# A change to a kernel

A Trainium2 kernel in raw Bass. Each change is traced through the code before it is run; then its result is given, and at the end why.

## The inputs

From the reference program:

~~~python
D_MODEL = 2048
BATCH = 1
SEQ = 256
DEPTH = 2
CHUNK = 64
N_META = 16
Q_BLOCK = 128
N_MIXERS = 4
NORM_EPS = 1e-6
LN_EPS = 1e-5
SWA_HEADS = 32
SWA_KV_HEADS = 8
SWA_GROUP = SWA_HEADS // SWA_KV_HEADS
SWA_HEAD_DIM = D_MODEL // SWA_HEADS
SWA_WINDOW = 128
SWA_WINDOW_CHUNKS = SWA_WINDOW // CHUNK
DIFF_HEAD_DIM = 128
DIFF_HEADS = D_MODEL // (2 * DIFF_HEAD_DIM)
CONV_WIDTH = 31
MLA_HEADS = 16
MLA_Q_RANK = 512
MLA_KV_RANK = 512
MLA_NOPE_DIM = 128
MLA_ROPE_DIM = 64
MLA_V_DIM = 128
ROPE_THETA = 10000.0
D_FF = 4 * D_MODEL
N_SWA_LAYERS = (DEPTH + N_MIXERS - 1) // N_MIXERS
N_DIFF_LAYERS = (DEPTH + N_MIXERS - 2) // N_MIXERS
N_CONV_LAYERS = (DEPTH + N_MIXERS - 3) // N_MIXERS
N_MLA_LAYERS = (DEPTH + N_MIXERS - 4) // N_MIXERS
kernel_name = "hybrid_chunk_causal_interleaved_trunk"
~~~

The reference program's inputs, by name, type and shape:

~~~text
x: float32 [1, 256, 2048]
meta_tokens: float32 [16, 2048]
mix_pre_g: float32 [2, 2048]
mix_post_g: float32 [2, 2048]
ffn_pre_g: float32 [2, 2048]
ffn_post_g: float32 [2, 2048]
swa_w_in: float32 [1, 2048, 3072]
swa_sinks: float32 [1, 32]
swa_w_out: float32 [1, 2048, 2048]
diff_w_in: float32 [1, 2048, 6144]
diff_lam_q1: float32 [1, 128]
diff_lam_k1: float32 [1, 128]
diff_lam_q2: float32 [1, 128]
diff_lam_k2: float32 [1, 128]
diff_subln_g: float32 [1, 256]
diff_w_out: float32 [1, 2048, 2048]
conv_w_pw1: float32 [0, 2048, 4096]
conv_b_pw1: float32 [0, 4096]
conv_w_dw: float32 [0, 31, 2048]
conv_b_dw: float32 [0, 2048]
conv_ln_g: float32 [0, 2048]
conv_ln_b: float32 [0, 2048]
conv_w_pw2: float32 [0, 2048, 2048]
conv_b_pw2: float32 [0, 2048]
mla_w_in: float32 [0, 2048, 1088]
mla_q_norm_g: float32 [0, 512]
mla_kv_norm_g: float32 [0, 512]
mla_w_uq: float32 [0, 512, 3072]
mla_w_ukv: float32 [0, 512, 4096]
mla_w_out: float32 [0, 2048, 2048]
ffn_w1: float32 [2, 2048, 8192]
ffn_w2: float32 [2, 8192, 2048]
~~~

## The kernel

This version passes the check below. Parts that the changes do not touch are left out, as marked.

~~~python
from contextlib import ExitStack, contextmanager
import math
import numpy as np
import concourse.bass as bass
from concourse import mybir
from concourse.alu_op_type import AluOpType as ALU
F32 = mybir.dt.float32
F32R = mybir.dt.float32r
ACT = mybir.ActivationFunctionType
AX = mybir.AxisListType
P = 128
D = 2048
SEQ = 256
META = 16
L = META + SEQ
KC = D // P
# ... lines 17 to 21 left out
UNITS = 4
UK = KC // UNITS
GW = 256
GT = GW // P
SWA_DH = 64
SWA_KV = 8
SWA_PAIRS = SWA_KV // 2
KV_GROUPS = 2 * SWA_KV * SWA_DH // GW
META_PAD = 32
SWA_WIN = 2 * CHUNK
SWA_KEYS = META + SWA_WIN
DIFF_HEADS = 8
PANEL = D // GW
BLOCKS = D_FF // D
G_SWA = 0
G_SWA_Q = G_SWA + KV_GROUPS
G_WOUT0 = G_SWA_Q + PANEL
G_FFN0 = G_WOUT0 + PANEL
G_DIFF = G_FFN0 + 2 * PANEL * BLOCKS
G_WOUT1 = G_DIFF + 3 * DIFF_HEADS
G_FFN1 = G_WOUT1 + PANEL
GROUPS = G_FFN1 + 2 * PANEL * BLOCKS
LAMBDA_INIT = 0.8 - 0.6 * math.exp(-0.3)
GAIN_LOADS = 4
SMALL_LOADS = 4 + 1 + 1
MIX_PRE, MIX_POST, FFN_PRE, FFN_POST = range(4)
ATT0, ATT1, AUX, STAT = 4, 5, 6, 7
SWA_N = [META + CHUNK] + [SWA_KEYS] * 3
SWA_OFF = [0, 80, 224, 368]
DIFF_N = [META + CHUNK * (c + 1) for c in range(NQ)]
DIFF_BANK = [ATT0, ATT1, ATT1, ATT0]
DIFF_OFF = [0, 0, DIFF_N[1], DIFF_N[0]]
# ... lines 54 to 59 stand in the diff
BY_CHUNK = [(g, s) for s in range(UNITS) for g in range(2)]
# ... lines 61 to 67 stand in the diff
    def __init__(self, eng, sem):
        self.eng, self.sem, self.value, self.marks = eng, sem, 0, 0
    def mark(self, instruction):
        instruction.then_inc(self.sem, 1)
        self.value = self.value + 1
        self.marks += 1
    def wait(self):
        self.eng.wait_ge(self.sem, self.value)
    @contextmanager
    def turns(self, i, count, per):
        before, marks = self.value, self.marks
        self.value = before + i * per
        yield
        assert self.marks - marks == per, (self.marks - marks, per)
        self.value, self.marks = before + count * per, marks + count * per
def trunk(nc, a, out):
    ctx = ExitStack()
    with ctx:
        def sb(name, shape, dt=F32):
            return ctx.enter_context(nc.sbuf_tensor(name, shape, dt))
        def sem(name):
            return ctx.enter_context(nc.semaphore(name))
        ps = ctx.enter_context(nc.psum_tensor("ps", [P, 8, 512], F32))
        raw = sb("raw", [P, UNITS, UK, GW])
        w_hi = sb("w_hi", [P, UNITS, UK, GW], F32R)
        w_lo = sb("w_lo", [P, UNITS, UK, GW], F32R)
        h = sb("h", [P, KC, L])
        x_hi = sb("x_hi", [P, KC, L], F32R)
        x_lo = sb("x_lo", [P, KC, L], F32R)
        y = sb("y", [P, KC, L])
        z_hi = sb("z_hi", [P, KC, L], F32R)
        z_lo = sb("z_lo", [P, KC, L], F32R)
# ... lines 100 to 118 left out
        sink = sb("sink", [P, KC])
        sink_rows = sb("sink_rows", [P, 2 * KC])
# ... lines 121 to 151 left out
        inv = sb("inv", [P, 2, NQ])
        table = sb("table", [P, 2])
        eps = sb("eps", [P, 2])
        mq = sb("mq", [P, 7])
        coef = sb("coef", [P, NQ, CHUNK])
        pt_win = sb("pt_win", [P, 2, 512])
        pt_meta = sb("pt_meta", [META, SEQ])
        pt_keys = sb("pt_keys", [P, 2, P])
        pt_mq = sb("pt_mq", [P, P])
        def v_tiles(j):
            return (relu, sq)[j // 2][:, j % 2, :]
        v_first = sq_sum[:, :, :].rearrange("p m t -> p (m t)")[:, 0:SWA_PAIRS * P]
        meta_rows = [pt_win[0:META, :, :].rearrange("p t k -> p (t k)"), kv[0:META, 0:D // 2]]
        def swa_o(t, e):
            return ps[0:SWA_DH, ATT0 + t, :].rearrange("p (c e r) -> p c e r", c=NQ, e=2)[:, :, e, :]
        def swa_z(z, e, tile):
            return z[CHUNK * e:CHUNK * (e + 1), tile, META:L].rearrange("p o (c r) -> p (o c) r", c=NQ)
        def meta_o(e):
            return ps[0:SWA_DH, STAT, 2 * P:3 * P].rearrange("p (g e t r) -> p g e t r", g=2, e=2, t=2)[:, :, e, :, :]
        def meta_z(z, e, tiles):
            return z[CHUNK * e:CHUNK * (e + 1), tiles, 0:META].rearrange("p (g t) r -> p g t r", g=2)
        o_norm = sq[:, :, 0:SEQ]
        o_sq = relu[:, :, 0:SEQ]
        o_inv = rpost[:, 0:SEQ]
        landed = [sem(f"landed{s}") for s in range(UNITS)]
        gains_in = sem("gains_in")
        small_in = sem("small_in")
        rows_in = [sem(f"rows_in{i}") for i in range(4)]
# ... lines 180 to 185 stand in the diff
        lo_ready = sem("lo_ready")
        units_used = sem("units_used")
        tile_done = sem("tile_done")
        drained = sem("drained")
        vec = sem("vec")
        sca = sem("sca")
        eps_ready = sem("eps_ready")
        cols_done = sem("cols_done")
        sinks_ready = sem("sinks_ready")
        cols_ready = sem("cols_ready")
        lam_ready = sem("lam_ready")
        turned = sem("turned")
        y_scaled = sem("y_scaled")
        h_ready = sem("h_ready")
        x_hi_ready = sem("x_hi_ready")
        x_ready = sem("x_ready")
        h_sq_ready = sem("h_sq_ready")
        summed = sem("summed")
        pre_sum_ready = sem("pre_sum_ready")
        pre_stat = sem("pre_stat")
        pre_std = sem("pre_std")
        y_ready = sem("y_ready")
        y_sq_ready = sem("y_sq_ready")
        y_gained = sem("y_gained")
        y_sum_ready = sem("y_sum_ready")
        post_stat = sem("post_stat")
        post_std = sem("post_std")
        relu_ready = sem("relu_ready")
# ... lines 214 to 266 left out
        A = slice(0, L)
        @block.sync
        def _(sp):
            def load_unit(u, src, s):
                slot = u % UNITS if isinstance(u, int) else s
                if not isinstance(u, int) or u >= UNITS:
                    sp.wait_ge(lo_ready, u - UNITS + 1)
                sp.dma_start(raw[:, slot], src[:, UK * s:UK * (s + 1)]).then_inc(landed[slot], 16)
# ... lines 275 to 277 left out
            def load_two(G, srcs, order):
                for i, (g, s) in enumerate(order):
                    if G == G_SWA and i <= UNITS:
                        load_rows(i) if i < UNITS else small_loads()
                    load_unit(UNITS * G + i, srcs[g], s)
            def small_loads():
# ... lines 284 to 286 left out
                sp.dma_start(sink_rows[:, :], a["swa_sinks"].broadcast_to([P, 2 * KC])).then_inc(small_in, 16)
# ... lines 288 to 297 left out
            load_two(G_SWA, [swa_cols(D), swa_cols(D + GW)], BY_CHUNK)
            load(G_SWA + 2, swa_cols(D + 2 * GW))
            load(G_SWA + 3, swa_cols(D + 3 * GW))
# ... lines 301 to 307 left out
            def mlp(G, layer):
                w1 = a["ffn_w1"][layer].rearrange("(k p) n -> p k n", p=P)
                w2 = a["ffn_w2"][layer].rearrange("(b k p) n -> p (b k) n", p=P, b=BLOCKS)
                panel(G, w1, 0, BY_CHUNK)
                panel(G + PANEL, w2[:, 0:KC, :])
                with sp.Fori(1, BLOCKS) as b:
                    panel(G + 2 * PANEL * b, w1, b * D)
                    panel(G + 2 * PANEL * b + PANEL, w2[:, bass.ds(b * KC, KC), :])
            panel(G_WOUT0, a["swa_w_out"][0].rearrange("(k p) n -> p k n", p=P), 0, LATE_LAST)
            mlp(G_FFN0, 0)
# ... lines 318 to 320 left out
            load_two(G_DIFF, [diff_cols(2, 0), diff_cols(1, 0)], BY_CHUNK)
            with sp.Fori(0, DIFF_HEADS - 1) as hd:
                load(G_DIFF + 2 + 3 * hd, diff_cols(0, hd))
                load(G_DIFF + 3 + 3 * hd, diff_cols(2, hd + 1))
                load(G_DIFF + 4 + 3 * hd, diff_cols(1, hd + 1))
            load(G_DIFF + 2 + 3 * (DIFF_HEADS - 1), diff_cols(0, DIFF_HEADS - 1))
            panel(G_WOUT1, a["diff_w_out"][0].rearrange("(k p) n -> p k n", p=P), 0, LATE_LAST)
            mlp(G_FFN1, 1)
# ... lines 329 to 335 left out
        def _(pool):
# ... lines 337 to 346 left out
            pool.affine_select(out=fold[:, :], in_=fold[:, :], compare_op=ALU.not_equal, fill=1.0,
                               base=-CHUNK, pattern=[[-1, CHUNK]], channel_multiplier=1).then_inc(consts, 1)
            pool.memset(q[:, :], 0.0).then_inc(zeroed, 1)
            pool.memset(q_meta[:, :], 0.0).then_inc(zeroed, 1)
            pool.memset(p_win[:, :, 0, META + CHUNK:], 0.0).then_inc(zeroed, 1)
            pool.memset(p_keys[:, :, :, :], 0.0).then_inc(zeroed, 1)
            pool.memset(pt_mq[:, :], 0.0).then_inc(zeroed, 1)
            def h_sum(B):
                pool.wait_ge(h_sq_ready, KC * B + 2)
                pool.tensor_tensor(pre_sum[:, :], y[:, 0, :], y[:, 1, :], ALU.add).then_inc(summed, 1)
                for c in range(2, KC):
                    pool.wait_ge(h_sq_ready, KC * B + c + 1)
                    pool.wait_ge(summed, (KC - 1) * B + c - 1)
                    pool.tensor_tensor(pre_sum[:, :], pre_sum[:, :], y[:, c, :], ALU.add).then_inc(summed, 1)
                pool.wait_ge(summed, (KC - 1) * (B + 1))
                pool.sem_inc(pre_sum_ready, 1)
            h_sum(0)
            def pair_v(j):
                pool.tensor_tensor(vz, v_meta[:, bass.ds(P * j, P)].unsqueeze(1).broadcast_to([P, NQ, P]),
                                   chunk_rows[:, :].unsqueeze(2).broadcast_to([P, NQ, P]), ALU.mult
                                   ).then_inc(pair_v_ready, 1)
                pool.tensor_copy(vw, v_wins[:, bass.ds(3 * P * j, 3 * P)]).then_inc(pair_v_ready, 1)
            pool.wait_ge(v_ready, 1)
            pair_v(0)
            pool.wait_ge(v_ready, SWA_PAIRS)
            with pool.Fori(1, SWA_PAIRS) as j:
                pool.wait_ge(pv_done, 4 * j)
                pool.sem_inc(pair_begun, 1)
# ... lines 375 to 384 stand in the diff
                pool.tensor_tensor(h[:, c0:c1, X], h[:, c0:c1, X], y[:, c0:c1, X], ALU.add).then_inc(h_pool_ready, c1 - c0)
        @block.tensor
        def _(pe):
            def last_unit(G, hi, lo, tok):
                n, s = tok.stop - tok.start, UNITS - 1
                pe.wait_ge(lo_ready, UNITS * G + s + 1)
                for m in range(GT):
                    acc, cols = ps[:, 2 + m, 0:n], slice(P * m, P * (m + 1))
                    for kk in range(UK):
                        c = UK * s + kk
                        pe.matmul(acc, w_hi[:, s, kk, cols], hi[:, c, tok], start=False, stop=False)
                        pe.matmul(acc, w_hi[:, s, kk, cols], lo[:, c, tok], start=False, stop=False)
                        last = pe.matmul(acc, w_lo[:, s, kk, cols], hi[:, c, tok], start=False, stop=(c == KC - 1))
                    last.then_inc(units_used if m == GT - 1 else tile_done, 1)
            def unit(u, slot, G, s, parity, hi, lo, tok, ready=None, ready_lo=None):
                n = tok.stop - tok.start
                if s == 0 and (not isinstance(G, int) or G > 1):
                    pe.wait_ge(drained, G - 1)
                pe.wait_ge(lo_ready, u + 1)
                for kk in range(UK):
                    c = UK * s + kk
                    if ready:
                        ready(c)
                    for m in range(GT):
                        acc, cols = ps[:, 2 * parity + m, 0:n], slice(P * m, P * (m + 1))
                        pe.matmul(acc, w_lo[:, slot, kk, cols], hi[:, c, tok], start=(c == 0), stop=False)
                        pe.matmul(acc, w_hi[:, slot, kk, cols], hi[:, c, tok], start=False, stop=False)
                    if ready_lo:
                        ready_lo(c)
                    for m in range(GT):
                        acc, cols = ps[:, 2 * parity + m, 0:n], slice(P * m, P * (m + 1))
                        last = pe.matmul(acc, w_hi[:, slot, kk, cols], lo[:, c, tok], start=False,
                                         stop=(c == KC - 1))
                last.then_inc(units_used, 1)
            def group(G, parity, hi, lo, tok, ready=None, at=None):
                for s in range(UNITS):
                    unit(UNITS * G + s, s, G, s, parity, hi, lo, tok, ready)
                    for work in (at or {}).get(s, ()):
                        work()
            def two_groups(G, order, hi, lo, tok, ready, at=None, ready_lo=None):
                for i, (g, s) in enumerate(order):
# ... lines 426 to 434 stand in the diff
                          stop=True).then_inc(pre_stat, 1)
            def post_stat_sum(p, tok, ended):
                n = tok.stop - tok.start
                if not ended:
                    pe.wait_ge(y_sum_ready, (PANEL - 1) * (p + 1))
                for m in range(GT):
                    if ended:
                        pe.wait_ge(y_sq_ready, Y_STEPS * p + PANEL + m)
                    src = sq if ended else sq_sum
                    last = pe.matmul(ps[:, STAT, 0:n], ones[:, :], src[:, m, tok], start=(m == 0 and not ended),
                                     stop=(m == GT - 1 and ended))
                if ended:
                    last.then_inc(post_stat, 1)
            pe.wait_ge(consts, 6)
            def x_turn(chunks):
                for c in chunks:
                    half, c_half = c // (KC // 2), c % (KC // 2)
                    if c % 4 == 0:
                        pe.wait_ge(rows_in[c // 4], 16 * (2 if c_half else 3))
                    if c >= 4:
                        pe.wait_ge(h_ready, c - 3)
                    b = 4 + c % 4
                    pe.transpose(ps[:, b, 0:META], meta_rows[half][:, P * c_half:P * (c_half + 1)],
                                 ident[0:META, 0:META])
                    for r in range(2):
                        last = pe.transpose(ps[:, b, META + P * r:META + P * (r + 1)],
                                            rows[:, r, P * c:P * (c + 1)], ident[:, :])
                    last.then_inc(turned, 1)
            def lambda_turn():
                pe.wait_ge(small_in, 16 * SMALL_LOADS)
                pe.wait_ge(h_ready, KC)
                pe.transpose(ps[:, ATT1, 0:6], lam_rows[:, :], ident[0:6, 0:6]).then_inc(cols_done, 1)
            def lambda_sums():
                pe.wait_ge(cols_ready, 3)
                pe.wait_ge(h_ready, KC)
                pe.matmul(ps[:, ATT0, 0:2], ones[:, :], lam_prod[:, :], start=True, stop=True).then_inc(cols_done, 1)
# ... lines 471 to 477 stand in the diff
                for w in range(3):
                    t0 = META + CHUNK * w
                    pe.transpose(ps[:, ATT0 + j, P * w:P * (w + 1)], src[:, t0:t0 + P], ident[:, :])
                last = pe.transpose(ps[:, ATT0 + j, 3 * P:4 * P], v_first[:, P * j:P * (j + 1)], ident[:, :])
                last.then_inc(v_turned, 1)
            def swa_scores(j, g):
                pe.wait_ge(q_ready, 2 * j + g + 1)
                n = 4 * j + 2 * g
                if not isinstance(n, int) or n > 0:
                    pe.wait_ge(o_ready, n)
                k0 = (2 * j + g) * L
                for t in range(2):
                    for c in range(NQ):
                        qc = q[:, P * (NQ * t + c):P * (NQ * t + c + 1)]
                        keys = [(0, SWA_N[c])] if c < 2 else [(0, META), (META + CHUNK * (c - 1), SWA_WIN)]
                        col = SWA_OFF[c]
                        for at, nk in keys:
                            last = pe.matmul(ps[:, ATT0 + t, col:col + nk], qc, k_all[:, bass.ds(k0 + at, nk)],
                                             start=True, stop=True)
                            col += nk
                    last.then_inc(s_done, 1)
            def meta_scores(j):
                for g in range(2):
                    last = pe.matmul(ps[:, STAT, META * g:META * (g + 1)], q_meta[:, :],
                                     k_all[:, bass.ds((2 * j + g) * L, META)], start=True, stop=True)
                last.then_inc(ms_done, 1)
            def swa_turn(n):
                for t in range(2):
# ... lines 506 to 513 left out
            def swa_values(j, g):
                n = 4 * j + 2 * g
                pe.wait_ge(pair_v_ready, 2 * (j + 1))
                pe.wait_ge(pt_keys_ready, 2 * j + g + 1)
                for t in range(2):
                    pe.wait_ge(pt_win_ready, n + t + 1)
                    pe.sem_inc(begun, 1)
                    for c in range(NQ):
                        cols = slice(P * c, P * (c + 1))
                        o = ps[0:SWA_DH, ATT0 + t, cols]
                        dv = slice(SWA_DH * g, SWA_DH * (g + 1))
                        pe.matmul(o, vz[:, c, dv], pt_keys[:, t, :],
                                  start=True, stop=False)
                        win = slice(P * max(c - 1, 0) + SWA_DH * g, P * max(c - 1, 0) + SWA_DH * (g + 1))
                        last = pe.matmul(o, vw[:, win], pt_win[:, t, cols], start=False, stop=True)
                    last.then_inc(pv_done, 1)
            def meta_turn(j):
                pe.wait_ge(mpn_ready, j + 1)
                pe.transpose(ps[0:META, STAT, P:2 * P], p_meta[:, :], ident[:, :]).then_inc(mpt_done, 1)
            def meta_values(j):
                pe.wait_ge(mpt_ready, j + 1)
                pe.sem_inc(begun, 1)
                for g in range(2):
                    last = pe.matmul(ps[0:SWA_DH, STAT, 2 * P + CHUNK * g:2 * P + CHUNK * (g + 1)],
                                     vz[:, 0, SWA_DH * g:SWA_DH * (g + 1)],
                                     pt_mq[:, CHUNK * g:CHUNK * (g + 1)], start=True, stop=True)
                last.then_inc(mpv_done, 1)
            def first(j):
                return {0: [lambda: swa_scores(j, 0)], 2: [lambda: swa_turn(4 * j)],
                        3: [lambda: swa_values(j, 0)]}
            def second(j):
# ... lines 545 to 554 stand in the diff
            pe.wait_ge(v_ready, SWA_PAIRS)
            group(G_SWA_Q + 1, 1, x_hi, x_lo, A, at=first(0))
            with pe.Fori(1, SWA_PAIRS) as j:
                group(G_SWA_Q + 2 * j, 0, x_hi, x_lo, A, at=second(j - 1))
                group(G_SWA_Q + 2 * j + 1, 1, x_hi, x_lo, A, at=first(j))
            DONE = "done"
            def panel(G, hi, lo, tok, ready=None, order=None, at=None):
                if order:
                    two_groups(G, order, hi, lo, tok, ready, at)
                elif ready != DONE:
                    group(G, 0, hi, lo, tok, ready)
                    group(G + 1, 1, hi, lo, tok)
                with pe.Fori(1, PANEL // 2 - 1) as i:
                    group(G + 2 * i, 0, hi, lo, tok)
                    group(G + 2 * i + 1, 1, hi, lo, tok)
                group(G + PANEL - 2, 0, hi, lo, tok)
            def mlp(G, layer, tok, B, p):
                n = tok.stop - tok.start
                def z_chunk(b):
                    z0 = PANEL * (BLOCKS * layer + b)
                    return lambda c: pe.wait_ge(z_ready, z0 + c // GT + 1) if c % GT == 0 else None
                def blocks(b, ready=None):
                    G1 = G + 2 * PANEL * b
                    panel(G1, x_hi, x_lo, tok, ready)
                    group(G1 + PANEL - 1, 1, x_hi, x_lo, tok)
                    panel(G1 + PANEL, z_hi, z_lo, tok, z_chunk(b))
                x_groups(G, B, tok, {6: [lambda: pre_stat_sum(B, n)]})
                blocks(0, DONE)
                group(G + 2 * PANEL - 1, 1, z_hi, z_lo, tok)
# ... lines 584 to 598 left out
            panel(G_WOUT0, z_hi, z_lo, A, z_parts, LATE_LAST, at)
            last_group(G_WOUT0 + PANEL - 1, A, 0)
            mlp(G_FFN0, 0, A, 1, 1)
# ... lines 602 to 651 left out
            x_groups(G_DIFF, 2, A, {6: [lambda: pre_stat_sum(2)]})
            first = lambda hd: {0: [lambda: diff_scores(hd)], 2: [lambda: diff_turn(hd)], 3: [lambda: diff_values(hd)]}
            second = lambda hd: {0: [lambda: diff_stat(hd)]}
            def head(hd, o, at=None):
                G = G_DIFF + 2 + 3 * hd
                group(G, o, x_hi, x_lo, X, at=at)
                group(G + 1, 1 - o, x_hi, x_lo, A, at=first(hd))
                group(G + 2, o, x_hi, x_lo, A, at={**second(hd), 1: [lambda: dv_turn(hd + 1)]})
# ... lines 660 to 664 left out
            group(G_DIFF + 2 + 3 * hd, 1, x_hi, x_lo, X)
# ... lines 666 to 670 left out
            mlp(G_FFN1, 1, X, 3, 3)
            for n in range(8):
                c4, r = n // 2, n % 2
                by_pool = sum(c1 - c0 for c0, c1 in POOL_BLOCKS if c1 <= 4 * (c4 + 1))
                pe.wait_ge(h_ready, KC * 4 + 4 * (c4 + 1) - by_pool)
                if by_pool:
                    pe.wait_ge(h_pool_ready, by_pool)
                if n >= 4:
                    pe.wait_ge(out_ready, n - 3)
                for i in range(4):
                    last = pe.transpose(ps[:, n % 4, P * i:P * (i + 1)],
                                        h[:, 4 * c4 + i, META + P * r:META + P * (r + 1)], ident[:, :])
                last.then_inc(out_turned, 1)
        @block.scalar
        def _(act):
            own = Tally(act, sca)
            def split_hi(G, s):
                act.wait_ge(landed[s], 16 * (G + 1))
                if not isinstance(G, int) or G > 0:
                    act.wait_ge(units_used, UNITS * (G - 1) + s + 1)
                act.activation(w_hi[:, s], raw[:, s], ACT.Copy).then_inc(hi_ready, 1)
            def slot(G, at=None, following=UNITS):
                for s in range(UNITS):
                    if s < following:
                        split_hi(G + 1, s)
                    for work in (at or {}).get(s, ()):
                        work()
            def two_slots(G, at):
                slot(G, at)
                slot(G + 1, {i - UNITS: work for i, work in at.items()})
            def x_split(B, c, gain):
                act.wait_ge(h_ready, KC * B + c + 1)
                act.activation(x_hi[:, c, :], h[:, c, :], ACT.Copy,
                               scale=gains[:, gain + c:gain + c + 1]).then_inc(x_hi_ready, 1)
# ... lines 705 to 716 stand in the diff
            def h_square(c0, c1):
                act.activation(y[:, c0:c1, :], h[:, c0:c1, :], ACT.Square).then_inc(h_sq_ready, c1 - c0)
            def pre_root(B, n=L):
                act.wait_ge(pre_stat, B + 1)
                act.activation(std[:, L - n:L], ps[:, STAT, 0:n], ACT.Sqrt, bias=eps_norm,
                               scale=1.0 / D).then_inc(pre_std, 1)
            eps_norm = eps[:, 0:1]
            eps_ln = eps[:, 1:2]
            for i, name in enumerate(("mix_pre_g", "mix_post_g", "ffn_pre_g", "ffn_post_g")):
                act.dma_start(gain_rows[2 * KC * i:2 * KC * (i + 1), :],
                              a[name].rearrange("l (c p) -> (l c) p", p=P)).then_inc(gains_in, 16)
            act.wait_ge(eps_ready, 3)
            use_table(ACT.Sqrt)
            act.wait_ge(cols_ready, 1)
            operand(0, G_SWA, column(MIX_PRE, 0, 0))
            def swa_exp(n):
                for t in range(2):
                    act.wait_ge(neg_ready, n + t + 1)
                    for c in range(NQ):
                        act.activation(p_win[:, t, c, 0:SWA_N[c]],
                                       ps[:, ATT0 + t, SWA_OFF[c]:SWA_OFF[c] + SWA_N[c]], ACT.Exp,
                                       bias=neg[:, t, c:c + 1], scale=SWA_DH ** -0.5,
                                       accum_out=total[:, t, c:c + 1])
                    act.activation(e_sink[:, t, :], neg[:, t, :], ACT.Exp,
                                   bias=sink_at(n, t)).then_inc(p_ready, 1)
            def sink_at(n, t):
                return sink[:, bass.ds(n + t, 1)]
            def meta_exp(j):
# ... lines 745 to 773 left out
            slot(G_SWA + 1, {0: [lambda: pre_root(0), lambda: use_table(ACT.Exp)]})
            slot(G_SWA + 2)
            act.wait_ge(cols_done, 3)
            act.activation(lam_exp[:, :], ps[:, ATT0, 0:2], ACT.Exp).then_inc(lam_ready, 1)
            slot(G_SWA + 3)
# ... lines 779 to 792 left out
            def final_panel(G, p, gain, following=UNITS - 1, at=None):
# ... lines 794 to 801 left out
                for m in range(GT):
                    act.wait_ge(y_ready, Y_STEPS * p + PANEL + m)
                    act.activation(sq[:, m, :], y[:, KC - GT + m, :], ACT.Square).then_inc(y_sq_ready, 1)
                act.wait_ge(y_sq_ready, Y_STEPS * (p + 1))
                for m in range(GT):
                    c = KC - GT + m
                    y_gain(slice(c, c + 1), slice(gain + c, gain + c + 1))
            def post_root(p, tok):
                act.wait_ge(post_stat, p + 1)
                n = tok.stop - tok.start
                act.activation(std[:, tok], ps[:, STAT, 0:n], ACT.Sqrt, bias=eps_norm,
                               scale=1.0 / D).then_inc(post_std, 1)
            def mlp(G, layer, p, B, n, gain, following=UNITS - 1):
                def hidden(b, i):
                    act.wait_ge(relu_ready, PANEL * (BLOCKS * layer + b) + i + 1)
                    own.mark(act.activation(sq[:, :, :], relu[:, :, :], ACT.Square))
                    own.wait()
                    act.activation(z_hi[:, bass.ds(GT * i, GT), :], sq[:, :, :], ACT.Copy).then_inc(z_hi_ready, 1)
                def up(b, i0=0):
                    G1 = G + 2 * PANEL * b
                    with act.Fori(i0, PANEL) as i, own.turns(i - i0, PANEL - i0, 1):
                        slot(G1 + i)
                        hidden(b, i)
                slot(G + 1, {0: [lambda: pre_root(B, n)], 1: [lambda: hidden(0, 0)]})
                hidden(0, 1)
                up(0, 2)
                with act.Fori(0, PANEL) as i:
                    slot(G + PANEL + i)
                with act.Fori(1, BLOCKS - 1) as b, own.turns(b - 1, BLOCKS - 2, PANEL):
                    up(b)
                    with act.Fori(0, PANEL) as i:
                        slot(G + 2 * PANEL * b + PANEL + i)
                up(BLOCKS - 1)
# ... lines 835 to 840 stand in the diff
            mlp(G_FFN0, 0, 1, 1, L, column(FFN_POST, 0, 0))
            boundary(2, G_DIFF, 1, column(MIX_PRE, 1, 0))
            def diff_exp(hd):
                act.wait_ge(dneg_ready, hd + 1)
                for c in range(NQ):
                    last = act.activation(p_diff[:, DIFF_AT[c]:DIFF_AT[c] + DIFF_N[c]],
                                          ps[:, DIFF_BANK[c], DIFF_OFF[c]:DIFF_OFF[c] + DIFF_N[c]], ACT.Exp,
                                          bias=neg[:, 0, c:c + 1], scale=P ** -0.5,
                                          accum_out=total[:, 0, c:c + 1])
                last.then_inc(dp_ready, 1)
            def diff_pt_meta(hd):
                act.wait_ge(dt_done, hd + 1)
                act.activation(pt_meta[:, :], ps[0:META, ATT0, 0:SEQ], ACT.Copy)
                act.activation(pt_win[:, 1, 0:2 * CHUNK], ps[:, ATT0, SEQ:SEQ + 2 * CHUNK],
                               ACT.Copy).then_inc(dt_meta_ready, 1)
            def diff_square(hd):
                act.wait_ge(dpv_done, hd + 1)
                act.activation(o_sq, ps[:, STAT, :].rearrange("p (f t) -> p f t", f=2),
                               ACT.Square).then_inc(o_sq_ready, 1)
            def diff_root(hd):
                act.wait_ge(o_stat, hd + 1)
                act.activation(std[:, 0:SEQ], ps[:, ATT0, 0:SEQ], ACT.Sqrt, bias=eps_ln,
                               scale=1.0 / GW).then_inc(o_std, 1)
            def diff_o_hi(hd):
                act.wait_ge(on_ready, hd + 1)
                act.activation(z_hi[:, bass.ds(2 * hd, 2), X], o_norm, ACT.Copy).then_inc(do_hi_ready, 1)
            slot(G_DIFF + 1, {0: [lambda: pre_root(2), lambda: use_table(ACT.Exp)]})
            first = lambda hd: {0: [lambda: diff_exp(hd), lambda: use_table(ACT.Sqrt)], 2: [lambda: diff_pt_meta(hd)],
                                3: [lambda: diff_square(hd)]}
            second = lambda hd: {0: [lambda: diff_root(hd), lambda: use_table(ACT.Exp), lambda: diff_o_hi(hd)]}
            def head(hd):
                slot(G_DIFF + 2 + 3 * hd)
                slot(G_DIFF + 3 + 3 * hd, first(hd))
                slot(G_DIFF + 4 + 3 * hd, second(hd))
# ... lines 875 to 877 left out
            slot(G_DIFF + 2 + 3 * hd)
            final_panel(G_WOUT1, 2, column(MIX_POST, 1, 0), at={**first(hd), **{UNITS + i: work for i, work in second(hd).items()}})
            boundary(3, G_FFN1, 2, column(FFN_PRE, 1, 0))
            mlp(G_FFN1, 1, 3, 3, SEQ, column(FFN_POST, 1, 0), 0)
# ... lines 882 to 887 left out
        def _(dve):
            own = Tally(dve, vec)
            def split_lo(G, s):
                dve.wait_ge(hi_ready, UNITS * G + s + 1)
                dve.tensor_tensor(w_lo[:, s], raw[:, s], w_hi[:, s].bitcast(F32), ALU.subtract).then_inc(lo_ready, 1)
            def slot(G, ended=None, at=None, following=UNITS):
                for s in range(UNITS):
# ... lines 895 to 897 left out
                    if s < following:
                        split_lo(G + 1, s)
# ... lines 900 to 914 left out
            def x_lo_split(B, c, gain):
                dve.wait_ge(x_hi_ready, KC * B + c + 1)
                dve.scalar_tensor_tensor(x_lo[:, c, :], h[:, c, :], gains[:, gain + c:gain + c + 1],
                                         x_hi[:, c, :].bitcast(F32), ALU.mult, ALU.subtract).then_inc(x_ready, 1)
            def pre_inverse(B):
                dve.wait_ge(pre_std, B + 1)
# ... lines 921 to 926 left out
            for c in range(KC + 1):
                if c < KC:
# ... lines 929 to 933 left out
                if c:
                    x_lo_split(0, c - 1, column(MIX_PRE, 0, 0))
                    for u in FIRST_SPLITS.get(c - 1, ()):
                        split_lo(u // UNITS, u % UNITS)
            def sinks():
# ... lines 939 to 944 left out
                for e in range(2):
                    half = slice(CHUNK * e, CHUNK * (e + 1))
                    own.mark(dve.tensor_copy(sink[half, :], sink_rows[half, e:2 * KC:2]))
# ... lines 948 to 953 left out
                for g in range(2):
                    for e in range(2):
                        r = slice(32 * (2 * g + e), 32 * (2 * g + e) + 32)
                        of_tile = [sink_rows[r, 4 * g + 2 * t + e:2 * KC:8] for t in range(2)]
# ... lines 958 to 962 left out
                dve.sem_inc(sinks_ready, 1)
# ... lines 964 to 972 left out
            def v_out(i):
# ... lines 974 to 977 left out
                scaled((relu, sq)[i][:, :, :], i, A).then_inc(v_out_ready, 1)
                free(v_out_ready, i + 1)
            def free(made, value):
                dve.wait_ge(made, value)
                dve.sem_inc(drained, 1)
# ... lines 983 to 1048 left out
            def swa_o_lo(n):
                for t in range(2):
                    dve.wait_ge(o_hi_ready, n + t + 1)
                    for e in range(2):
                        tile = bass.ds(n + t, 1)
                        last = dve.tensor_tensor(swa_z(z_lo, e, tile), swa_o(t, e), swa_z(z_hi, e, tile).bitcast(F32),
                                                 ALU.subtract)
                    last.then_inc(o_ready, 1)
            def meta_o_lo(j):
                dve.wait_ge(mo_hi_ready, j + 1)
                for e in range(2):
                    tiles = bass.ds(4 * j, 4)
                    last = dve.tensor_tensor(meta_z(z_lo, e, tiles), meta_o(e), meta_z(z_hi, e, tiles).bitcast(F32),
                                             ALU.subtract)
# ... lines 1063 to 1072 left out
            slot(G_SWA + 1, lambda: k_out(1),
                 {0: [lambda: pre_inverse(0), lambda: first_done(G_SWA), lambda: k_out(0)]})
            sinks()
            slot(G_SWA + 2, lambda: v_out(0))
            slot(G_SWA + 3, lambda: v_out(1), {1: [lambda: v_turn_out(0)], 2: [lambda: v_turn_out(1)]})
            dve.wait_ge(lam_ready, 1)
            own.wait()
            own.mark(dve.scalar_tensor_tensor(map_sign[CHUNK:P, :], lam_exp[CHUNK:P, 1:2], -LAMBDA_INIT,
                                              lam_exp[CHUNK:P, 0:1], ALU.add, ALU.subtract))
# ... lines 1082 to 1087 left out
            def y_sum(p, i):
# ... lines 1089 to 1092 left out
                dve.sem_inc(y_sum_ready, 1)
# ... lines 1094 to 1097 left out
            def final_panel(G, p, tok, add, following=UNITS - 1, at=None):
# ... lines 1099 to 1103 left out
                        dve.tensor_copy(dst, src).then_inc(y_ready, 1)
                    free(y_ready, Y_STEPS * p + i + 1)
                own.mark(dve.memset(sq_sum[:, :, :], 0.0))
                if at is not None:
                    two_slots(G, lambda: (y_out(0, 0), y_sum(p, 0)), lambda: y_out(1, 1), at)
                    y_sum(p, 1)
                start = 1 if at is not None else 0
                with dve.Fori(start, PANEL // 2 - 1) as i, own.turns(i - start, PANEL // 2 - 1 - start, 2):
                    for o in range(2):
                        slot(G + 2 * i + o, lambda: y_out(2 * i + o, o))
                        y_sum(p, 2 * i + o)
                slot(G + PANEL - 2, lambda: y_out(PANEL - 2, 0))
                y_sum(p, PANEL - 2)
                def last_tiles():
                    dve.wait_ge(tile_done, p + 1)
                    for m in range(GT):
                        if m == GT - 1:
                            group_done(G + PANEL - 1)
                        dst, src = y[:, KC - GT + m, tok], ps[:, 2 + m, 0:columns(tok)]
                        if add:
                            dve.tensor_tensor(dst, dst, src, ALU.add).then_inc(y_ready, 1)
                        else:
                            dve.tensor_copy(dst, src).then_inc(y_ready, 1)
                    free(y_ready, Y_STEPS * (p + 1))
                slot(G + PANEL - 1, following=following)
                last_tiles()
            def boundary(B, G, p, pre, tok):
                def operand(c0, c1):
# ... lines 1132 to 1138 stand in the diff
                n = columns(tok)
                for b, (c0, c1) in enumerate(H_BLOCKS):
                    some = slice(c0, c1)
                    dve.wait_ge(y_gained, KC * p + c1)
                    own.mark(dve.tensor_tensor(y[:, some, tok], y[:, some, tok],
                                               rpost[:, tok].unsqueeze(1).broadcast_to([P, c1 - c0, n]), ALU.mult))
                    if pre is not None and b:
                        operand(*H_BLOCKS[b - 1])
                    own.wait()
                    if pre is None and (c0, c1) in POOL_BLOCKS:
                        dve.sem_inc(y_scaled, 1)
                    else:
                        dve.tensor_tensor(h[:, some, tok], h[:, some, tok], y[:, some, tok],
                                          ALU.add).then_inc(h_ready, c1 - c0)
                if pre is not None:
                    operand(*H_BLOCKS[-1])
            def mlp(G, layer, p, B, tok, following):
                n = columns(tok)
                def up_out(i, parity):
                    dve.scalar_tensor_tensor(relu[:, :, tok], ps[:, 2 * parity:2 * parity + 2, 0:n], 0.0,
                                             rstd[:, tok].unsqueeze(1).broadcast_to([P, 2, n]), ALU.max,
                                             ALU.mult).then_inc(relu_ready, 1)
                    free(relu_ready, i)
                def z_split(b, i):
                    dve.wait_ge(z_hi_ready, number(b, i))
                    dve.tensor_tensor(z_lo[:, tiles_of(i), :], sq[:, :, :], z_hi[:, tiles_of(i), :].bitcast(F32),
                                      ALU.subtract).then_inc(z_ready, 1)
                def number(b, i):
# ... lines 1167 to 1172 left out
                def down(b):
                    G2 = G + 2 * PANEL * b + PANEL
                    def y_add(i, parity):
# ... lines 1176 to 1181 left out
                        dve.sem_inc(drained, 1)
# ... lines 1183 to 1185 left out
                slot(G + 1, lambda: up_out(number(0, 1), 1),
                     {0: [lambda: pre_inverse(B), lambda: first_done(G), lambda: up_out(number(0, 0), 0)],
# ... lines 1188 to 1196 left out
            final_panel(G_WOUT0, 0, A, False, at=second(SWA_PAIRS - 1))
            boundary(1, G_FFN0, 0, column(FFN_PRE, 0, 0), A)
            mlp(G_FFN0, 0, 1, 1, A, UNITS - 1)
            boundary(2, G_DIFF, 1, column(MIX_PRE, 1, 0), A)
# ... lines 1201 to 1234 left out
            def diff_o_lo(hd):
                dve.wait_ge(do_hi_ready, hd + 1)
                dve.tensor_tensor(z_lo[:, bass.ds(2 * hd, 2), X], o_norm, z_hi[:, bass.ds(2 * hd, 2), X].bitcast(F32),
                                  ALU.subtract).then_inc(do_ready, 1)
            slot(G_DIFF + 1, lambda: tiles_out(k, 1, A, dk_ready, 1),
                 {0: [lambda: pre_inverse(2), lambda: first_done(G_DIFF), lambda: tiles_out(vt, 0, A, dvt_ready, 1)]})
            first = lambda hd: {0: [lambda: diff_max(hd), lambda: diff_coef(hd)], 2: [lambda: diff_pt_win(hd)]}
            second = lambda hd: {0: [lambda: diff_norm(hd), lambda: diff_o_lo(hd)]}
            def head(hd, o, at=None):
                G = G_DIFF + 2 + 3 * hd
                slot(G, lambda: tiles_out(dq, o, X, dq_ready, hd + 1), at)
                slot(G + 1, lambda: tiles_out(vt, 1 - o, A, dvt_ready, hd + 2), first(hd))
                slot(G + 2, lambda: tiles_out(k, o, A, dk_ready, hd + 2), {**second(hd), 1: [lambda: dv_out(hd + 1)]})
# ... lines 1248 to 1253 left out
            slot(G_DIFF + 2 + 3 * hd, lambda: tiles_out(dq, 1, X, dq_ready, hd + 1))
            final_panel(G_WOUT1, 2, X, False, at={**first(hd), **{UNITS + i: work for i, work in second(hd).items()}})
            boundary(3, G_FFN1, 2, column(FFN_PRE, 1, 0), X)
            mlp(G_FFN1, 1, 3, 3, X, 0)
# ... lines 1258 to 1274 left out
~~~

## The check

Each version is built for the chip and then run in the instruction-level simulator with its race detector on. The run must end, and the outputs must be finite and agree with the reference within bounds. A version can fail by a data race, a semaphore race, a deadlock, NaN or inf, wrong values, a read of memory that it has not written, or a refusal by the build. The simulator fills memory that was never written with NaN and refuses most reads of bytes that still belong to an earlier tile.

## Change 1, to the kernel above

~~~diff
--- before.py
+++ after.py
@@ -54,6 +54,7 @@
 DIFF_PAD = [META + P, META + P, META + 2 * P, META + 2 * P]
 DIFF_AT = [0, 144, 288, 560]
 DIFF_P = 832
+X_AHEAD = 6
 H_BLOCKS = [(0, 1), (1, 2)] + [(c, c + 2) for c in range(2, KC, 2)]
 POOL_BLOCKS = [H_BLOCKS[i] for i in (2, 4, 6)]
 Y_STEPS = PANEL + 1
@@ -61,7 +62,7 @@
 LATE_LAST = [(g, s) for g in range(2) for s in range(UNITS - 1)] + [(0, UNITS - 1), (1, UNITS - 1)]
 FIRST_DONE = 6
 SPLITS = {3: [3], 7: [4], 11: [5, 6], 15: [7]}
-FIRST_SPLITS = {3: [0], 5: [1], 7: [2], 10: [3], 12: [4], 15: [5, 6, 7]}
+FIRST_SPLITS = {1: [0], 5: [1], 8: [2], 10: [3], 12: [4], 15: [5, 6, 7]}
 def column(which, layer, c):
     return which * 2 * KC + layer * KC + c
 class Tally:
@@ -180,6 +181,7 @@
         stored = sem("stored")
         consts = sem("consts")
         zeroed = sem("zeroed")
+        pool_split = sem("pool_split")
         h_pool_ready = sem("h_pool_ready")
         pads_zeroed = sem("pads_zeroed")
         hi_ready = sem("hi_ready")
@@ -375,10 +377,17 @@
                 pool.wait_ge(mpv_done, j)
                 pool.sem_inc(pair_begun, 1)
                 pair_v(j)
+            def split_last(G):
+                s = UNITS - 1
+                pool.wait_ge(hi_ready, UNITS * G + s + 1)
+                pool.tensor_tensor(w_lo[:, s], raw[:, s], w_hi[:, s].bitcast(F32), ALU.subtract).then_inc(pool_split, 1)
+            split_last(G_FFN0)
             h_sum(1)
             pool.memset(p_diff[:, DIFF_N[0]:DIFF_PAD[0]], 0.0).then_inc(pads_zeroed, 1)
             pool.memset(p_diff[:, DIFF_AT[2] + DIFF_N[2]:DIFF_AT[3]], 0.0).then_inc(pads_zeroed, 1)
+            split_last(G_DIFF)
             h_sum(2)
+            split_last(G_FFN1)
             h_sum(3)
             for i, (c0, c1) in enumerate(POOL_BLOCKS):
                 pool.wait_ge(y_scaled, i + 1)
@@ -426,9 +435,12 @@
                     unit(UNITS * G + i, i % UNITS, G + g, s, g, hi, lo, tok, ready, ready_lo)
                     for work in (at or {}).get(i, ()):
                         work()
-            def x_groups(G, B, tok, at):
-                two_groups(G, BY_CHUNK, x_hi, x_lo, tok, lambda c: pe.wait_ge(x_hi_ready, KC * B + c + 1), at,
-                           lambda c: pe.wait_ge(x_ready, KC * B + c + 1))
+            def x_groups(G, B, tok, at, more=()):
+                more = iter(more)
+                def ready(c):
+                    x_turn([x for _, x in zip(range(1), more)])
+                    pe.wait_ge(x_hi_ready, KC * B + c + 1)
+                two_groups(G, BY_CHUNK, x_hi, x_lo, tok, ready, at, lambda c: pe.wait_ge(x_ready, KC * B + c + 1))
             def pre_stat_sum(B, n=L):
                 pe.wait_ge(pre_sum_ready, B + 1)
                 pe.matmul(ps[:, STAT, 0:n], ones[:, :], pre_sum[:, L - n:L], start=True,
@@ -471,7 +483,7 @@
             x_turn(range(0, 2))
             pe.wait_ge(gains_in, 16 * GAIN_LOADS)
             pe.transpose(ps[:, 0, 0:P], gain_rows[:, :], ident[:, :]).then_inc(cols_done, 1)
-            x_turn(range(2, 6))
+            x_turn(range(2, X_AHEAD))
             def v_turn(j):
                 pe.wait_ge(v_out_ready, j // 2 + 1)
                 src = v_tiles(j)
@@ -545,10 +557,7 @@
                 return {0: [lambda: swa_scores(j, 1), lambda: meta_scores(j)],
                         2: [lambda: swa_turn(4 * j + 2), lambda: meta_turn(j)],
                         3: [lambda: swa_values(j, 1), lambda: meta_values(j)]}
-            x_groups(G_SWA, 0, A, {
-                0: [lambda: x_turn(range(6, 9))], 1: [lambda: x_turn(range(9, 12))], 2: [lambda: x_turn(range(12, 14))],
-                3: [lambda: x_turn(range(14, 16))],
-                6: [lambda: pre_stat_sum(0)], 7: [lambda_turn]})
+            x_groups(G_SWA, 0, A, {6: [lambda: pre_stat_sum(0)], 7: [lambda_turn]}, range(X_AHEAD, KC))
             group(G_SWA + 2, 0, x_hi, x_lo, A, at={3: [lambda_sums]})
             group(G_SWA + 3, 1, x_hi, x_lo, A, at={1: [lambda: pe.wait_ge(lam_ready, 1), lambda: v_turn(0)], 2: [lambda: v_turn(1)]})
             group(G_SWA_Q, 0, x_hi, x_lo, A, at={1: [lambda: v_turn(2)], 2: [lambda: v_turn(3)]})
@@ -705,12 +714,11 @@
             def operand(B, G, gain):
                 for c in range(KC):
                     x_split(B, c, gain)
-                    if B == 0:
-                        h_square(c, c + 1)
-                    for c0, c1 in H_BLOCKS:
-                        if B and c1 == c + 1:
-                            h_square(c0, c1)
+                    if c % 2:
+                        h_square(c - 1, c + 1)
                     for u in (SPLITS if B else FIRST_SPLITS).get(c, ()):
+                        if B and u < UNITS:
+                            continue
                         split_hi(G + u // UNITS, u % UNITS)
             def use_table(func):
                 act.activation(table[:, 0:1], table[:, 1:2], func)
@@ -835,6 +843,7 @@
                 final_panel(G + (2 * BLOCKS - 1) * PANEL, p, gain, following)
             def boundary(B, G, p, gain):
                 post_root(p, A if p < 2 else X)
+                split_hi(G, UNITS - 1)
                 operand(B, G, gain)
             final_panel(G_WOUT0, 0, column(MIX_POST, 0, 0), at=second(SWA_PAIRS - 1))
             boundary(1, G_FFN0, 0, column(FFN_PRE, 0, 0))
@@ -1132,7 +1141,11 @@
                     for c in range(c0, c1):
                         x_lo_split(B, c, pre)
                         for u in SPLITS.get(c, ()):
-                            split_lo(G + u // UNITS, u % UNITS)
+                            if u < UNITS:
+                                dve.wait_ge(pool_split, B)
+                                dve.sem_inc(lo_ready, 1)
+                            else:
+                                split_lo(G + u // UNITS, u % UNITS)
                 dve.wait_ge(post_std, p + 1)
                 own.mark(dve.reciprocal(rpost[:, tok], std[:, tok]))
                 own.wait()
~~~

### Trace

1. Hunks in order.
 - New `X_AHEAD = 6`.
 - `FIRST_SPLITS` moves unit 0 from chunk 3 to chunk 1 and unit 2 from 7 to 8.
 - New semaphore `pool_split`.
 - Pool gains `split_last(G)` three times: it reads `raw[:, 3]` and `w_hi[:, 3]`, writes `w_lo[:, 3]`, waits on `hi_ready` and increments `pool_split`.
 - `x_groups` gains `more`, and its `ready` runs one `x_turn` (banks 4 to 7) before each `x_hi_ready` wait.
 - The first turns become `range(2, X_AHEAD)`, and the G_SWA call drops its `x_turn` hooks.
 - ACT `operand` squares in pairs and skips unit 3 when B > 0.
 - ACT `boundary` issues `split_hi(G, 3)` after `post_root`.
 - DVE replaces unit 3's split by a wait on `pool_split` and `dve.sem_inc(lo_ready, 1)`.

2. Iterator. `zip(range(1), more)` asks the range first, so when the range ends nothing is taken from `more` and lost. `ready` is called four times per unit, for both g. With `range(6, 16)`: unit 0 (c 0..3) turns 6, 7, 8, 9; unit 1 (g=1, s=0) turns 10..13; unit 2 (c 4, 5) turns 14, 15; later calls pass an empty list. In the other `x_groups` calls `more=()` is an empty iterator and no transpose is issued. All ten chunks are turned once, in order, so `turned` counts as before.

3. Could the first phase deadlock? PE has turned 0..5 before `x_groups`.
 - Unit 0 waits `lo_ready` 1. DVE reaches `split_lo(0, 0)` in trip c=2, after `x_lo_split(0, 1)`. ACT gives it `split_hi(0, 0)` after `x_split(1)`. Only turns 0..2 are needed.
 - In unit 0, turn 6 waits `h_ready` 3, 7 waits 4, 8 waits 5, 9 waits 6. All those copies come from turns 0..5. DVE trips 3..5 hold no split.
 - Unit 1 waits `lo_ready` 2: DVE trip 6 copies chunk 6 (turned in unit 0), then splits unit 1, and ACT's split follows `x_split(5)`.
 - Turns 10..13 wait `h_ready` 7..10, that is chunks 6..9, turned in unit 0. DVE trip 9 includes `split_lo` of unit 2, behind ACT's `x_split(8)`, which needs chunk 8 only.
 - Unit 2 waits `lo_ready` 3, met in trip 9. Turns 14 and 15 wait `h_ready` 11 and 12, chunks 10 and 11, turned in unit 1.
 - Unit 3 waits `lo_ready` 4, from trip 11 (chunk 10). Unit 4 waits 5, from trip 13, and its `split_hi` waits `units_used` 1, already met. Units 5..7 follow chunk 15, with `units_used` 2..4.
 No cycle appears. SP also sends row load 2 before unit 2 without a wait in the printed `load_unit` lines; lines 288 to 297 and 929 to 933 are left out, so the row waits and the h copy rest on the visible semaphores.

4. Do the moved turns collide in PSUM? `x_turn(c)` writes bank `4 + c % 4` after `h_ready >= c - 3`, so the copy of chunk c-4, the earlier tenant, is complete. The open accumulation groups use `2 * parity + m`, banks 0 to 3. By the Trainium skill's PSUM page, `first_mm` clears bits in its own 2 KiB bank only, so a transpose between two accumulating matmuls leaves their bits alone. `pre_stat_sum(0)` writes bank 7 at hook 6, after `pre_sum_ready`, which needs every square and so every h copy. `lambda_turn` waits `h_ready` KC. Bank 0's gain transpose is read before `cols_ready`; PE's first matmul there follows `x_hi_ready` 1, which ACT issues after that wait. Nothing overlaps.

5. Paired squares. For odd c, `h_square(c - 1, c + 1)` adds 2 to `h_sq_ready`: 2, 4, ..., 16 per boundary, the same total. Pool waits KC·B+2, then 3, 4, ... up to 16; value 4 satisfies both 3 and 4, and 16 is reached. For B > 0, squares 0 and 1 overwrite `y[:, 0:2]`, which DVE read in its h additions. `x_split(B, 1)` waited `h_ready` KC·B+2, raised on completion of the second addition, so both reads are over. Chunks 2 onward already went in pairs.

6. Unit 3 order on ACT. The final panel uses `following=UNITS - 1`, so it splits units 0..2 of G. Then `split_hi(G, 3)` brings `hi_ready` to 4G+4, and `operand` skips u=3 and continues with 4, 5, 6, 7. The sequence of unit numbers is unchanged. It waits `landed[3]` 16(G+1): the load of unit 4G+3 waits `lo_ready` 4G, reached in the last panel. It waits `units_used` 4G, raised by `last_unit`'s last matmul, before `post_stat`. Nothing in that chain depends on the boundary.

7. Pool progress. `split_last(G_FFN0)` follows the SWA pair loop and precedes `h_sum(1)`; the next one follows `h_sum(1)` and the two pad memsets; the third follows `h_sum(2)`. DVE waits `pool_split` B = 1, 2, 3, matching G_FFN0, G_DIFF, G_FFN1. Does Pool's stop delay something DVE needs before chunk 3? `h_sum(B)` is needed only by PE's later statistic, and the pads are zeroed before the G_DIFF stop. ACT's split needs no DVE step of the boundary. The chain ACT → Pool → DVE → PE closes without a loop.

8. Memory order of slot 3. Earlier PE reads of `w_lo[:, 3]` end before ACT's `units_used` wait, hence before `hi_ready` releases Pool. Pool reads `raw` and `w_hi` after that same count. The next load into raw slot 3, unit 4G+7, waits `lo_ready` 4G+4, which now includes `sem_inc` after `pool_split`. `pool_split` fires on Pool's completed write; the skill's GPSIMD page says write completion means the data landed, on all eight cores. The next `split_hi` of slot 3 waits `units_used` 4G+4, after PE consumed it; DVE's unit 7 split follows that.

9. Can `dve.sem_inc(lo_ready, 1)` overtake an engine increment? A sequencer increment does not wait for engine work. The preceding `split_lo` calls, units 0..2, lie in the final panel. After them DVE waits `y_ready` in `last_tiles`, then waits `own` after the reciprocal and after each block's multiply. Those marked instructions are later on a queue the skill calls strict FIFO, so the splits are complete. Between that and chunk 3 only x_lo and h operations are issued, none incrementing `lo_ready`. The later unit 4 split is issued after `sem_inc`. Thus 4G+4 has one meaning.

10. Operand legality. Pool's `tensor_tensor` takes two SBUF inputs of [128, UK, 256] fp32 and writes the F32R tile with `ALU.subtract`; no PSUM operand. The output dtype is the one DVE wrote. The skill does not say that GpSimd rounds F32R differently, so a slight doubt stays. Sharing the port with DVE only blocks. No SBUF tensor is added.

11. Weighing. No fault was found on the printed lines. The riskiest new access is Pool's read of `raw[:, 3]` with its write of `w_lo[:, 3]`; `dve.wait_ge(pool_split, B)` ahead of `sem_inc(lo_ready, 1)` closes it for both PE and the next load. Remaining doubt lies with F32R on Pool and the left-out DVE lines. The forecast is that the version passes.

Verdict before the run: it passes the check (chance of passing: 84 in 100).

### Result

The version passed the check.

## Why change 1 passed

A near version deadlocked:

~~~text
DeadlockException: Deadlock detected!
simulate(): machine quiescent with 57 timeline(s) still parked — deadlock:
  core 0 I-1154: parked on SemWait { wait: SyncWait { sync_type: semaphore, id: 130, ant_name: Some("h_ready"), wait_mode: sem_ge_imm, wait_value: Some(11), wait_reg: None }, receive_overhead_ns: 29 }
  core 0 I-1176: parked on DeviceA
~~~

From that version to this one:

~~~diff
--- before.py
+++ after.py
@@ -439,5 +439,5 @@
                 more = iter(more)
                 def ready(c):
-                    x_turn([x for x, _ in zip(more, range(1))])
+                    x_turn([x for _, x in zip(range(1), more)])
                     pe.wait_ge(x_hi_ready, KC * B + c + 1)
                 two_groups(G, BY_CHUNK, x_hi, x_lo, tok, ready, at, lambda c: pe.wait_ge(x_ready, KC * B + c + 1))
~~~

The riskiest edit moves the remaining transposes into `ready`, since DVE's h copies and PE's later turns wait on each other. `x_turn([x for _, x in zip(range(1), more)])` keeps it right. `zip` asks its arguments from left to right, so once `range(1)` ends, nothing more is taken from `more`. Calls of `ready` turn 6, 7, up to 15, one each, and each turn's `pe.wait_ge(h_ready, c - 3)` needs only a chunk turned earlier.

The near version writes `zip(more, range(1))`. Each call then takes a second value before `range(1)` ends, and discards it. The turns become 6, 8, 10, 12, 14. Before turn 14 only 6 + 4 = 10 turns exist, yet it waits `h_ready` 14 - 3 = 11. If each h copy waits for its own turn (those lines are left out), `h_ready` stops at 10.

The message shows a wait for `h_ready` 11. I-1154 is likely PE's turn 14 or ACT's `x_split` of chunk 10, which waits for 11 too; the engine is not named. The deciding rule, the order in which `zip` asks its arguments, is Python's and not the chip's; the printed line shows where it acts.

Pool's new split is ordered by `dve.wait_ge(pool_split, B)` before `dve.sem_inc(lo_ready, 1)`.

The trace in hindsight. The forecast was right. Step 2 decided it: it saw that the range is asked first, so no chunk is lost from `more`, which is exactly the line where the near version differs. Step 3 then showed that each turn's `h_ready` wait is met by an earlier turn. No step that the verdict rests on is false. Step 9's "only x_lo and h operations" leaves out the y multiply of the next block, which DVE also issues before chunk 3's `sem_inc`; it increments `vec` and not `lo_ready`, so the conclusion holds. Step 3 rested partly on left-out lines for the row loads and the h copy, and step 10 left open how GpSimd writes F32R. The pass settles both for the simulator; the F32R rounding on a chip is not run.

To carry over. When a shared iterator is drained piecewise through `zip` while emitting instructions, check which argument is asked first, list the values each call yields, and compare the emitted count with the semaphore values later waits need.
